# A change to a kernel

A Trainium2 kernel in raw Bass. Each change is traced through the code before it is run; then its result is given, and at the end why.

## The inputs

From the reference program:

~~~python
D_MODEL = 1024
BATCH = 1
SEQ = 512
DEPTH = 1
DEC_BATCH = 8
DEC_SEQ = 4
PAST_LEN = 2048
PAGE_SIZE = 128
HEAD_DIM = 64
ATTN_WIDTH = D_MODEL // 2
ATTN_HEADS = ATTN_WIDTH // HEAD_DIM
SSM_WIDTH = D_MODEL - ATTN_WIDTH
SSM_GROUP_CH = 16
SSM_GROUPS = SSM_WIDTH // SSM_GROUP_CH
SSM_STATE = 64
WINDOWS = (128, 512, 2048)
DILATIONS = (1, 4, 16)
MAX_WINDOW = 2048
N_BUCKETS = 32
MAX_EXACT = 16
BUCKET_MAX_DIST = 2048
N_EXPERT_GROUPS = 4
EXPERTS_PER_GROUP = 4
EXPERT_TOP_K = 2
D_EXPERT = 512
NORM_EPS = 1e-6
DT_MIN = 1e-3
DT_MAX = 1e-1
F32 = jnp.float32
kernel_name = "hymba_dilated_s5_hmoe_step"
~~~

The reference program's inputs, by name, type and shape:

~~~text
x_prompt: float32 [1, 512, 1024]
x_sample: float32 [8, 4, 1024]
c_prompt: float32 [1, 1024]
c_sample: float32 [8, 1024]
cache_k: float32 [1, 8, 2048, 8, 64]
cache_v: float32 [1, 8, 2048, 8, 64]
state_ssm_re: float32 [1, 8, 32, 64]
state_ssm_im: float32 [1, 8, 32, 64]
rel_bias: float32 [32, 8]
ada_w: float32 [1, 1024, 6144]
ada_b: float32 [1, 6144]
norm1_g: float32 [1, 1024]
w_in: float32 [1, 1024, 2048]
ssm_a_re: float32 [1, 32, 64]
ssm_a_im: float32 [1, 32, 64]
ssm_log_dt: float32 [1, 32]
ssm_b_re: float32 [1, 32, 64, 16]
ssm_b_im: float32 [1, 32, 64, 16]
ssm_c_re: float32 [1, 32, 16, 64]
ssm_c_im: float32 [1, 32, 16, 64]
ssm_d: float32 [1, 32, 16]
glu_a: float32 [1, 32, 16, 16]
glu_b: float32 [1, 32, 16, 16]
attn_out_g: float32 [1, 512]
ssm_out_g: float32 [1, 512]
w_out: float32 [1, 1024, 1024]
norm2_g: float32 [1, 1024]
router_g_w: float32 [1, 1024, 4]
router_g_b: float32 [1, 4]
router_e_w: float32 [1, 4, 1024, 4]
router_e_b: float32 [1, 4, 4]
w_gate: float32 [1, 4, 4, 1024, 512]
w_up: float32 [1, 4, 4, 1024, 512]
w_down: float32 [1, 4, 4, 512, 1024]
final_norm_g: float32 [1024]
~~~

## The kernel

This version passes the check below. Parts that the changes do not touch are left out, as marked.

~~~python
from contextlib import ExitStack
import numpy as np
import concourse.bass as bass
from concourse import mybir
F32 = mybir.dt.float32
U32 = mybir.dt.uint32
I32 = mybir.dt.int32
ALU = mybir.AluOpType
ACT = mybir.ActivationFunctionType
AX = mybir.AxisListType
P = 128
D = 1024
KD = D // P
SEQ = 512
NSEQ, TDEC = 8, 4
NS = NSEQ * TDEC
NTOK = SEQ + NS
HALF = NTOK // 2
TW = [P] * (SEQ // P) + [NS]
NT = len(TW)
QT = SEQ // P
ORDER3 = (0, 1, 2, QT, 3)
HEADS, DH = 8, 64
AW = HEADS * DH
NC = NSEQ + 1
PAST = 2048
WINDOWS, DILATIONS = (128, 512, 2048), (1, 4, 16)
BUCKETS, MAX_EXACT = 32, 16
GRP, GC, ST = 32, 16, 64
STT = GRP * ST // P
CH = 128
NG, EPG = 4, 4
NE = NG * EPG
FE = 512
EPS = 1e-6
EXTRA = 8
NTILE = NE + EXTRA
NEG = -1.0e30
CROWS = [r for r in range(PAST) if r >= PAST - WINDOWS[1] or r % DILATIONS[2] < TDEC]
CK = len(CROWS)
CB = CK // P
DK = CK + NS
SLOT = 4096
R1 = 4
R2 = 6
N_ADA, N_WIN = 12, 4
IT_ADA, IT_WIN = 0, N_ADA
IT_OH = IT_WIN + N_WIN
IT_KV = IT_OH + 1
IT_WO = IT_KV + 2 * NSEQ
N_ITEMS = IT_WO + 2
def _bucket(dist):
    d = np.maximum(dist, MAX_EXACT).astype(np.float32)
    log_part = MAX_EXACT + (np.log(d / np.float32(MAX_EXACT)) / np.float32(np.log(PAST / MAX_EXACT))
                            * np.float32(BUCKETS - MAX_EXACT)).astype(np.int32)
    return np.where(dist < MAX_EXACT, dist, np.minimum(log_part, BUCKETS - 1))
def _distance_rows(dist):
    n = np.zeros(dist.shape, np.int64)
    for w, r in zip(WINDOWS, DILATIONS):
        n += (dist >= 0) & (dist <= w) & (dist % r == 0)
    out = np.zeros((BUCKETS + 1,) + dist.shape, np.float32)
    b = _bucket(np.maximum(dist, 0))
    for i in range(BUCKETS):
        out[i] = (b == i) & (n > 0)
    out[BUCKETS] = np.where(n > 0, np.log(np.maximum(n, 1)), NEG)
    return out
# ... lines 67 to 100 left out
CONST, CCOL = _constants()
_dist0 = SEQ - 1 - np.arange(640)
OH_PROMPT = _distance_rows(_dist0)
# ... lines 104 to 106 left out
OH_DECODE = _distance_rows(np.concatenate([_cached, _new], axis=1)).reshape(BUCKETS + 1, TDEC * DK)
PC = {}
# ... lines 109 to 113 left out
NPAR = _at
class Order:
    def __init__(self, eng, sem, base=0):
        self.eng, self.sem, self.n = eng, sem, base
    def __call__(self, ins):
        ins.then_inc(self.sem, 1)
        self.n += 1
        self.eng.wait_ge(self.sem, self.n)
def build(nc, I, O):
    ctx = ExitStack()
    with ctx:
        _build(nc, I, O, ctx)
def _build(nc, I, O, ctx):
    B0 = 16512
    def at(name, shape, off, dt=F32):
        assert off % 32 == 0 and B0 + off + 4 * int(np.prod(shape[1:])) <= 229368, name
        return nc.alloc_sbuf_tensor_at(name, shape, dt, offset=B0 + off)
    def sem(name):
        return ctx.enter_context(nc.semaphore(name))
    RING, E, C, SM = 0, 65536, 98304, 98304 + 6656
    HT, QK, V, U = 106496, 123904, 141312, 151552
    TAB, W = 160256, 176640
# ... lines 136 to 144 left out
    NCC = CONST.shape[1]
    assert NCC * 4 <= 6656, NCC
    const = at("const", [P, NCC], C)
    def cst(name, rows=P):
        a, b = CCOL[name]
        return const[0:rows, a:b]
    sm_at = [SM]
    def small(name, cols, rows=P, dt=F32):
        t = at(name, [rows, cols], sm_at[0], dt)
        sm_at[0] += (4 * cols + 31) // 32 * 32
        assert sm_at[0] <= HT, name
        return t
# ... lines 157 to 217 left out
    def rt(name, shape, dt=F32):
        n = int(np.prod(shape[1:])) * 4
        if rt_at[0] <= W < rt_at[0] + n:
            rt_at[0] = W + 29440
        t = at(name, shape, rt_at[0], dt)
        rt_at[0] += (n + 31) // 32 * 32
        return t
    lg = rt("logits", [P, NT, 20])
    g4a, g4b, g4c = [rt(n, [P, NT, 4]) for n in ("g4a", "g4b", "g4c")]
    ghot = rt("ghot", [P, NT, 4])
# ... lines 228 to 254 left out
    ps = nc.alloc_psum_tensor("ps", [P, 8, 512], F32)
    mod_d = nc.dram_tensor("mod_d", [N_ADA, P, P], F32).ap()
    g_d = nc.dram_tensor("g_d", [HEADS, 640], F32).ap()
    h2_d = nc.dram_tensor("h2_d", [NTOK, D], F32).ap()
    y_d = nc.dram_tensor("y_d", [NTILE * P, D], F32).ap()
    made = {}
    def s(name):
        if name not in made:
            made[name] = sem("s_" + name)
        return made[name]
# ... lines 265 to 273 left out
    def mod_rows(n, first):
        return bass.AP(mod_d.tensor, 2 * first * P * P, [[0, P], [P * P, 2 * n], [32 * P, 4], [1, P]])
    def mod_rows_seq(n, first):
        return bass.AP(mod_d.tensor, P + 2 * first * P * P, [[P, NSEQ], [P * P, 2 * n], [32 * P, 4], [1, P]])
    def wait_item(eng, i):
        eng.wait_ge(rfull[i % R1], 16 * (i // R1 + 1))
# ... lines 280 to 295 left out
    def tok(j):
        return slice(j * P, j * P + TW[j])
# ... lines 298 to 379 left out
        def expert(e, u):
            for w, (name, k) in enumerate((("w_gate", KD), ("w_up", KD), ("w_down", FE // P))):
                yield (w, ering[3 * u + w][:, :].rearrange("p (k n) -> p k n", k=k),
                       I[name][bass.ds(e, 1)].rearrange("a (k p) n -> p (a k) n", p=P))
# ... lines 384 to 418 left out
        def mod_chunk(c):
            pool.wait_ge(s("adae"), c + 1)
            m = modsb[:, c, :]
            ins = pool.tensor_tensor(m, m, modrow[:, c, :], ALU.add)
            if c in (2, 3, 8, 9):
                o(ins)
                ins = pool.tensor_tensor(m, m, modrow[:, N_ADA + 2 * (c // 6) + c % 2, :], ALU.mult)
            ins.then_inc(s("modg"), 1)
# ... lines 427 to 496 left out
        def turned(out_re, out_im, cs, sn, b, tq):
            lr, li = gr[b][:, :, CH - 1], gi[b][:, :, CH - 1]
            pool.tensor_tensor(out_re[:, tq], lr, cs, ALU.mult)
            pool.tensor_tensor(ctmp[:, 0:4], li, sn, ALU.mult)
            pool.tensor_tensor(out_im[:, tq], lr, sn, ALU.mult)
            o(pool.tensor_tensor(ctmp[:, 4:8], li, cs, ALU.mult))
            pool.tensor_tensor(out_re[:, tq], out_re[:, tq], ctmp[:, 0:4], ALU.subtract)
            o(pool.tensor_tensor(out_im[:, tq], out_im[:, tq], ctmp[:, 4:8], ALU.add))
# ... lines 505 to 528 left out
        def gather(t):
            u = t % 2
            if t >= 2:
                pool.wait_ge(s("xgp"), t - 1)
                pool.wait_ge(s_xg[u], 16 * (t // 2))
            pool.indirect_dma_start(xg[:, u, :], None, h2_d, bass.IndirectOffsetOnAxis(ap=gidx[:, t:t + 1], axis=0))\
                .then_inc(s_xg[u], 16)
# ... lines 536 to 560 left out
        def f(out, in_, func, **kw):
            return nc.scalar.activation(out, in_, func, **kw)
        def root(a, b, w, width):
            return f(stat[0:w, 16 + a:16 + b], stat[0:w, a:b], ACT.Sqrt, scale=1.0 / width, bias=epst[0:w, :])
# ... lines 565 to 573 left out
        def mod_chunk(c):
            act.wait_ge(s("ada"), c + 1)
            f(modsb[:, c, :], ps[:, c % 2, 0:P], ACT.Copy, bias=1.0 if c in (2, 3, 8, 9) else 0.0)\
                .then_inc(s("adae"), 1)
            act.wait_ge(s("modg"), c + 1)
            act.dma_start(mod_d[c], modsb[:, c, :]).then_inc(s_modst[c // 4], 16)
# ... lines 580 to 634 left out
        def gelu_in(n, w):
            act.wait_ge(s("yread"), n + 1)
            f(y2[:, :, 0:w], yd[:, :, 0:w], ACT.Square, scale=float(np.sqrt(0.044715))).then_inc(s("ysq"), 1)
            act.wait_ge(s("gin"), n + 1)
            f(th[:, :, 0:w], y2[:, :, 0:w], ACT.Tanh, scale=float(np.sqrt(2.0 / np.pi))).then_inc(s("gth"), 1)
        def gelu_gate(n, w):
            act.wait_ge(s("glut"), n + 1)
            f(th[:, :, 0:w], ps[:, 3, 0:4 * w].rearrange("p (a b) -> p a b", a=4), ACT.Tanh, scale=0.25)\
                .then_inc(s("gate"), 1)
        def gelu_end(n, w, t0):
            act.wait_ge(s("gated"), n + 1)
            for q in range(4):
                f(mixT[:, 4 + q, t0:t0 + w], y2[:, q, 0:w], ACT.Copy, scale=gains[:, 8 + q:9 + q])
            f(yd[:, :, 0:w], y2[:, :, 0:w], ACT.Square, scale=0.25).then_inc(s("gsq"), 1)
        def dec_exp(g):
            act.wait_ge(s("dSm"), g + 1)
            f(dP[:, :], dP[:, :], ACT.Exp, bias=dstat[:, 4:5], accum_out=dstat[:, 5:6]).then_inc(s("dP"), 1)
        def dec_probs(g):
            act.wait_ge(s("dPt"), g + 1)
            if g:
                act.wait_ge(s("dOp"), 4 * g)
            f(dPT[:, 4:7, :], ps[:, 1, 0:3 * P].rearrange("p (a b) -> p a b", a=3), ACT.Copy)
            f(dPT[0:NS, 7, :], ps[0:NS, 1, 3 * P:4 * P], ACT.Copy).then_inc(s("dPta"), 1)
        def wo_a(p):
            act.wait_ge(s("woA"), p + 1)
            if p >= 2:
                act.wait_ge(s("x2"), p - 1)
            if ORDER3[p] < QT:
                ins = f(pt1[:, p % 2, :].rearrange("p (a b) -> p a b", a=2), ps[:, 0:2, :], ACT.Copy)
            else:
                ins = f(spread[:, :], ps[:, 0, 0:256], ACT.Copy)
            ins.then_inc(s("woa"), 1)
# ... lines 667 to 691 left out
        def h2T_half(p):
            j = ORDER3[p]
            act.wait_ge(s("hTp"), 2 * (NT + p) + 1)
            f(h2T[:, 0:4, tok(j)], ps[:, 6, 0:4 * TW[j]].rearrange("p (a b) -> p a b", a=4), ACT.Copy)\
                .then_inc(s("hTa"), 1)
# ... lines 697 to 722 left out
        def rows(t, u):
            act.wait_ge(s("xgp"), t + 1)
            f(xgT[:, u, 0:4, :], ps[:, 4, :].rearrange("p (a b) -> p a b", a=4), ACT.Copy).then_inc(s("xga"), 1)
        def gate(t, u):
            act.wait_ge(s("egate"), t + 1)
            f(a_t[:, u, :], ps[:, u, :], ACT.Tanh, scale=0.5).then_inc(s("eth"), 1)
        def hidden(t, u):
            act.wait_ge(s("aTp"), t + 1)
            f(aT[:, u, :, :], ps[:, u, :].rearrange("p (a b) -> p a b", a=4), ACT.Copy).then_inc(s("aTe"), 1)
        def finish(t, u, dst, waity):
            act.wait_ge(s("ey"), t + 1)
            if waity is not None:
                act.wait_ge(s_yst[u], waity)
            f(ysb[:, u, 0:512], ps[:, 6, :], ACT.Copy).then_inc(s("eya"), 1)
            act.wait_ge(s("eya"), t + 1)
            act.wait_ge(s("eyd"), t + 1)
            act.dma_start(dst, ysb[:, u, :]).then_inc(s_yst[u], 16)
        def y_tile(t):
            return y_d.rearrange("(t p) n -> t p n", p=P)[bass.ds(t, 1)].rearrange("t p n -> (t p) n")
# ... lines 742 to 778 left out
        def scale_first(j):
            w = TW[j]
            act.wait_ge(s_yg[j], 32)
            f(yg[0:w, j, 0, :], yg[0:w, j, 0, :], ACT.Copy, scale=w1[0:w, j:j + 1]).then_inc(s("yw"), 1)
        def last_root(j):
            w = TW[j]
            act.wait_ge(s("x3"), j + 1)
            f(ps[0:w, 0:2, :], x2[0:w, j, :].rearrange("p (a b) -> p a b", a=2), ACT.Square,
              accum_out=stat[0:w, j:j + 1]).then_inc(s("sq"), 1)
            act.wait_ge(s("sq"), 2 * NT + 3 + j)
            root(j, j + 1, w, D).then_inc(s("rt"), 1)
# ... lines 790 to 794 left out
    def _(dve):
# ... lines 796 to 854 left out
        def rstd(j, w, width, n):
            dve.wait_ge(s("sq"), n)
            dve.wait_ge(s("rt"), n)
            o(v.reciprocal(stat[0:w, 56 + j:57 + j], stat[0:w, 16 + j:17 + j]))
        def hT_half(j):
            w = TW[j]
            dve.wait_ge(s("hTp"), 2 * j + 2)
            v.tensor_copy(hT[:, 4:8, tok(j)], ps[:, 3 + 2 * (j % 2), 0:4 * w].rearrange("p (a b) -> p a b", a=4))\
                .then_inc(s("hTd"), 1)
        dve.wait_ge(s("bpad"), 1)
        for j in range(NT):
# ... lines 866 to 870 left out
            A = modP[:, 1, :] if j < QT else modS[:, 1, :]
# ... lines 872 to 877 left out
        def doubling(m):
# ... lines 879 to 884 left out
            C_, S_ = cosT[:, :, 0:m], sinT[:, :, 0:m]
# ... lines 886 to 901 left out
        def z_half(z):
            kind, c = divmod(z, 4)
            dve.wait_ge(s("z"), 2 * z + 2)
            dst = qkT[:, 4 * kind + c, HALF:NTOK] if kind < 2 else uT[:, c, HALF:NTOK]
            ts_(dst, ps[:, 6 + z % 2, 0:HALF], DH ** -0.5 if kind == 0 else 1.0, None, ALU.mult).then_inc(s("zd"), 1)
# ... lines 907 to 933 left out
        NST = HEADS * QT
        def row_max(st):
            h, qt = divmod(st, QT)
            b, m = st % 2, P * (qt + 1)
            dve.wait_ge(s("S"), st + 1)
            o(v.tensor_reduce(stat[:, 24 + b:25 + b], ps[:, b, 0:m], AX.X, ALU.max))
            ts_(stat[:, 26 + b:27 + b], stat[:, 24 + b:25 + b], -1.0, None, ALU.mult).then_inc(s("sm"), 1)
        def head_out(st):
            h, qt = divmod(st, QT)
            b = st % 2
            dve.wait_ge(s("P"), st + 1)
            v.reciprocal(stat[:, 30 + b:31 + b], stat[:, 28 + b:29 + b]).then_inc(s("rd"), 1)
            dve.wait_ge(s("rd"), st + 1)
            dve.wait_ge(s("pv"), st + 1)
            ts_(att[:, qt, DH * h:DH * (h + 1)], ps[:, 4 + qt, DH * h:DH * (h + 1)], stat[:, 30 + b:31 + b], None,
                ALU.mult).then_inc(s("att"), 1)
# ... lines 950 to 954 left out
        def att_out(j):
            w = TW[j]
            bank = 2 + j % 2 if j < QT else 5
            dve.wait_ge(s("attT"), j + 1)
            tt_(mixT[:, 0:4, tok(j)], ps[:, bank, 0:4 * w].rearrange("p (a b) -> p a b", a=4),
                gains[:, 4:8].unsqueeze(2).broadcast_to([P, 4, w]), ALU.mult).then_inc(s("attTe"), 1)
        def turn_in(i):
            q, b = i % 4, i % 2
            cs, sn = cosT[:, 4 * q:4 * q + 4, :], sinT[:, 4 * q:4 * q + 4, :]
            bre, bim = [ps[:, 5 + n, :].rearrange("p (a b) -> p a b", a=4) for n in range(2)]
            if i == 1:
                dve.wait_ge(s("kvst"), 48)
                dve.wait_ge(s("qbd"), 1)
            elif i == 0:
                dve.wait_ge(s("hout"), 1)
            else:
                dve.wait_ge(s("scan"), i - 1)
            dve.wait_ge(s("bu"), i + 1)
            tt_(xr[b][:, :, :], bre, cs, ALU.mult)
            tt_(ta[:, :, :], bim, sn, ALU.mult)
            tt_(xi[b][:, :, :], bim, cs, ALU.mult)
            tt_(tb[:, :, :], bre, sn, ALU.mult).then_inc(s("buread"), 1)
            dve.wait_ge(s("buread"), i + 1)
            tt_(xr[b][:, :, :], xr[b][:, :, :], ta[:, :, :], ALU.add)
            tt_(xi[b][:, :, :], xi[b][:, :, :], tb[:, :, :], ALU.subtract).then_inc(s("xadd"), 1)
        def scans(i):
            k, q = divmod(i, 4)
            b = i % 2
            dve.wait_ge(s("xadd"), i + 1)
            if i >= 2:
                dve.wait_ge(s("yp"), i)
            for r in range(4):
                t = 4 * q + r
                m = mag[:, t:t + 1].broadcast_to([P, CH])
                v.tensor_tensor_scan(gr[b][:, r, :], m, xr[b][:, r, :], 0.0 if k == 0 else car[:, t:t + 1],
                                     ALU.mult, ALU.add)
                ins = v.tensor_tensor_scan(gi[b][:, r, :], m, xi[b][:, r, :], 0.0 if k == 0 else cai[:, t:t + 1],
                                           ALU.mult, ALU.add)
            ins.then_inc(s("scan"), 1)
        def chunk(n):
            return (CH, CH * (n - 1)) if n else (NS, SEQ)
        def gelu_skip(n):
            w, t0 = chunk(n)
            dve.wait_ge(s("yp"), 4 * n + 1)
            for q in range(4):
                ins = stt(out=yd[:, q, 0:w], in0=uT[:, q, t0:t0 + w], scalar=gains[:, q:q + 1],
                          in1=ps[:, 7, w * q:w * (q + 1)], op0=ALU.mult, op1=ALU.add)
            ins.then_inc(s("yread"), 1)
        def gelu_cubic(n):
            w, t0 = chunk(n)
            dve.wait_ge(s("ysq"), n + 1)
            stt(out=y2[:, :, 0:w], in0=y2[:, :, 0:w], scalar=1.0, in1=yd[:, :, 0:w], op0=ALU.add, op1=ALU.mult)\
                .then_inc(s("gin"), 1)
        def gelu_out(n):
            w, t0 = chunk(n)
            dve.wait_ge(s("gth"), n + 1)
            stt(out=y2[:, :, 0:w], in0=th[:, :, 0:w], scalar=1.0, in1=yd[:, :, 0:w], op0=ALU.add, op1=ALU.mult)\
                .then_inc(s("gel"), 1)
        def gated(n):
            w, t0 = chunk(n)
            dve.wait_ge(s("gate"), n + 1)
            ga = ps[:, 2, 0:4 * w].rearrange("p (a b) -> p a b", a=4)
            stt(out=y2[:, :, 0:w], in0=th[:, :, 0:w], scalar=1.0, in1=ga, op0=ALU.add, op1=ALU.mult)\
                .then_inc(s("gated"), 1)
        def ssum(n):
            j = n - 1 if n else QT
            dve.wait_ge(s("ssp"), n + 1)
            v.tensor_copy(dstat[:, 8 + j:9 + j], ps[:, 2, 0:1]).then_inc(s("gluo"), 1)
        def dec_softmax(g):
            dve.wait_ge(s("dS"), 4 * (g + 1))
            if g == 0:
                dve.wait_ge(s("statest"), 16)
            if g:
                dve.wait_ge(s("dPt"), g)
            flat = ps[:, 0:2, :].rearrange("p a b -> p (a b)")
            o(v.tensor_tensor_reduce(out=dP[:, 0:CK], in0=flat[:, 0:CK], in1=dbias[:, 0:CK], scale=1.0,
                                     scalar=-3.0e38, op0=ALU.add, op1=ALU.max, accum_out=dstat[:, 0:1]))
            o(v.tensor_tensor_reduce(out=dP[:, CK:DK], in0=flat[:, CK:DK], in1=nbias[:, NS * g:NS * g + NS], scale=1.0,
                                     scalar=-3.0e38, op0=ALU.add, op1=ALU.max, accum_out=dstat[:, 1:2]))
            o(tt_(dstat[:, 2:3], dstat[:, 0:1], dstat[:, 1:2], ALU.max))
            ts_(dstat[:, 4:5], dstat[:, 2:3], -1.0, None, ALU.mult).then_inc(s("dSm"), 1)
        def dec_probs(g):
            dve.wait_ge(s("dP"), g + 1)
            o(v.reciprocal(dstat[:, 6:7], dstat[:, 5:6]))
            dve.wait_ge(s("dPt"), g + 1)
            if g:
                dve.wait_ge(s("dOp"), 4 * g)
            v.tensor_copy(dPT[:, 0:4, :], ps[:, 0, :].rearrange("p (a b) -> p a b", a=4)).then_inc(s("dPtd"), 1)
        def dec_out(g):
            dve.wait_ge(s("dOp"), 4 * (g + 1))
            stt(out=dO[:, g, :], in0=ps[:, 4, :], scalar=dstat[:, 6:7], in1=cst("headsel"),
                op0=ALU.mult, op1=ALU.mult).then_inc(s("dOe"), 1)
        dve.wait_ge(s("att"), NST)
        for i in range(16):
            n, part = divmod(i, 4)
            if i == 8:
                dec_out(0)
            if i == 4:
                dec_probs(0)
            turn_in(i)
            if i == 14:
                dec_probs(1)
            if i == 0:
                dve.wait_ge(s("rt"), NT + 1)
                o(v.reciprocal(stat[:, 56:56 + QT], stat[:, 16:16 + QT]))
                for j in range(QT):
                    ts_(att[:, j, :], att[:, j, :], stat[:, 56 + j:57 + j], None, ALU.mult).then_inc(s("attn"), 1)
            if part == 1:
                if n:
                    ssum(n - 1)
                gelu_skip(n)
            if part == 2:
                gelu_out(n)
            scans(i)
            if i == 0:
                for j in range(QT):
                    att_out(j)
            if part == 1:
                gelu_cubic(n)
            if part == 3:
                gated(n)
            if i in (2, 12):
                dec_softmax(i // 8)
        dec_out(1)
        ssum(3)
        gelu_skip(4)
        gelu_cubic(4)
        dve.wait_ge(s("attSp"), 1)
        v.tensor_copy(att[0:NS, QT, :], ps[0:NS, 4, :]).then_inc(s("attS"), 1)
        gelu_out(4)
        rstd(QT, NS, AW, NT + 2)
        ts_(att[0:NS, QT, :], att[0:NS, QT, :], stat[0:NS, 56 + QT:57 + QT], None, ALU.mult).then_inc(s("attn"), 1)
        att_out(QT)
        gated(4)
        ssum(4)
        dve.wait_ge(s("gluo"), NT)
        dve.wait_ge(s("ssrt"), 1)
        o(v.reciprocal(rssm[:, 0:NT], dstat[:, 24:24 + NT]))
        o(v.memset(lg[:, :, :], 0.0))
        dve.wait_ge(s("mod3"), 112)
        def join(p):
            j = ORDER3[p]
            w = TW[j]
            dve.wait_ge(s("woa"), p + 1)
            dve.wait_ge(s("woS"), p + 1)
            m3 = mod3P if j < QT else mod3S
            p1 = pt1[0:w, p % 2, :]
            a = p1.rearrange("p (a b) -> p a b", a=2)
            if j < QT:
                stt(out=a, in0=ps[:, 2:4, :], scalar=rssm[:, j:j + 1], in1=a, op0=ALU.mult, op1=ALU.add)\
                    .then_inc(s("wog"), 1)
                dve.wait_ge(s("wog"), p + 1)
            else:
                o(stt(out=spread[:, :], in0=ps[:, 2, 0:256], scalar=rssm[:, j:j + 1], in1=spread[:, :],
                      op0=ALU.mult, op1=ALU.add))
                for c in range(4):
                    ins = v.tensor_copy(p1[:, 256 * c:256 * (c + 1)], spread[32 * c:32 * c + 32, :])
                ins.then_inc(s("wog"), 1)
                dve.wait_ge(s("wog"), p + 1)
            o(tt_(p1, p1, m3[0:w, 0, :], ALU.mult))
            dve.wait_ge(s_x3[p % 2], 16 * (p // 2 + 1))
            tt_(x2[0:w, j, :], p1, xt3[0:w, p % 2, :], ALU.add).then_inc(s("x2"), 1)
        def h2T_half(p):
            j = ORDER3[p]
            dve.wait_ge(s("hTp"), 2 * (NT + p) + 2)
            v.tensor_copy(h2T[:, 4:8, tok(j)], ps[:, 7, 0:4 * TW[j]].rearrange("p (a b) -> p a b", a=4))\
                .then_inc(s("hTd"), 1)
        def keep_logits(p):
            j = ORDER3[p]
            dve.wait_ge(s("lg"), p + 1)
            o(v.tensor_copy(lg[0:TW[j], j, :], ps[0:TW[j], 4, 20 * j:20 * j + 20]))
        for p, j in enumerate(ORDER3):
            w = TW[j]
            m3 = mod3P if j < QT else mod3S
            join(p)
            if p:
                h2T_half(p - 1)
            rstd(j, w, D, NT + 3 + p)
            stt(out=h2[0:w, p % 2, :], in0=x2[0:w, j, :], scalar=stat[0:w, 56 + j:57 + j], in1=m3[0:w, 2, :],
                op0=ALU.mult, op1=ALU.mult).then_inc(s("hA"), 1)
            dve.wait_ge(s("hA"), NT + p + 1)
            tt_(h2[0:w, p % 2, :], h2[0:w, p % 2, :], m3[0:w, 1, :], ALU.add).then_inc(s("h"), 1)
            if p:
                keep_logits(p - 1)
        h2T_half(NT - 1)
        keep_logits(NT - 1)
        G = lg[:, :, 0:4]
        Lv = lg[:, :, 4:20].rearrange("p j (g e) -> p j g e", g=NG)
        b4 = lambda a: a[:, :].unsqueeze(2).broadcast_to([P, NT, 4])
        first = cst("first").unsqueeze(1).broadcast_to([P, NT, 4])
        def first_max(hot, vals, top, t1):
            o(v.tensor_reduce(top[:, :], vals, AX.X, ALU.max))
            o(tt_(t1[:, :, :], vals, b4(top), ALU.is_equal))
            o(tt_(t1[:, :, :], t1[:, :, :], first, ALU.mult))
            o(v.tensor_reduce(gmax[:, :], t1[:, :, :], AX.X, ALU.max))
            o(tt_(hot[:, :, :], t1[:, :, :], b4(gmax), ALU.is_equal))
        first_max(ghot, G, gsum, g4c)
        tt_(g4a[:, :, :], G, b4(gsum), ALU.subtract).then_inc(s("gexpin"), 1)
        o(tt_(ghot[:, :, :], ghot[:, :, :], b4(cst("valid")), ALU.mult))
        e44 = lambda a: a[:, :, :].rearrange("p j (g e) -> p j g e", g=NG)
        gh4 = ghot[:, :, :].unsqueeze(3).broadcast_to([P, NT, NG, EPG])
        o(tt_(e44(e16), Lv, gh4, ALU.mult))
        o(v.tensor_reduce(esel[:, :, :], e16[:, :, :].rearrange("p j (g e) -> p j e g", g=NG), AX.X, ALU.add))
        first_max(o1, esel[:, :, :], v1, g4c)
        o(stt(out=esel[:, :, :], in0=o1[:, :, :], scalar=NEG, in1=esel[:, :, :], op0=ALU.mult, op1=ALU.add))
        first_max(o2, esel[:, :, :], v2, g4c)
        tt_(v2[:, :], v2[:, :], v1[:, :], ALU.subtract).then_inc(s("gexpin"), 1)
        for k, o_ in enumerate((o1, o2)):
            tt_(E12[:, k, :, :].rearrange("p j (g e) -> p j g e", g=NG), gh4,
                o_[:, :, :].unsqueeze(2).broadcast_to([P, NT, NG, EPG]), ALU.mult).then_inc(s("e12"), 1)
        dve.wait_ge(s("e12"), 2)
        tt_(M[:, :, :], E12[:, 0, :, :], E12[:, 1, :, :], ALU.add).then_inc(s("rM"), 1)
        dve.wait_ge(s("gexp"), 1)
        o(v.tensor_reduce(gsum[:, :], g4b[:, :, :], AX.X, ALU.add))
        dve.wait_ge(s("gexp"), 2)
        o(ts_(w1[:, :], w2[:, :], 1.0, None, ALU.add))
        o(tt_(w1[:, :], w1[:, :], gsum[:, :], ALU.mult))
        o(v.reciprocal(w1[:, :], w1[:, :]))
        o(tt_(w2[:, :], w2[:, :], w1[:, :], ALU.mult))
        dve.wait_ge(s("posp"), 1)
        v.tensor_copy(pos[:, :, :], ps[:, 0, 0:NT * NE].rearrange("p (j e) -> p j e", j=NT))
        o(v.tensor_copy(cnt[:, :], ps[:, 1, 0:NE]))
        o(ts_(nx[:, :], cnt[:, :], float(P), None, ALU.is_gt))
        for i in range(2, -(-NTOK // P)):
            o(stt(out=nx[:, :], in0=cnt[:, :], scalar=float(P * i), in1=nx[:, :], op0=ALU.is_gt, op1=ALU.add))
        o(v.tensor_tensor_scan(xb[:, :], cst("ones")[:, 0:NE], nx[:, :], 0.0, ALU.mult, ALU.add))
        o(tt_(xb[:, :], xb[:, :], nx[:, :], ALU.subtract))
        o(stt(out=nx2[:, :], in0=xb[:, :], scalar=float(P), in1=cst("exbase"), op0=ALU.mult, op1=ALU.add))
        bj = lambda a: a[:, :].unsqueeze(1).broadcast_to([P, NT, NE])
        o(ts_(slot[:, :, :], pos[:, :, :], float(P), None, ALU.is_ge))
        o(tt_(slot[:, :, :], slot[:, :, :], bj(nx2), ALU.mult))
        o(tt_(slot[:, :, :], slot[:, :, :], pos[:, :, :], ALU.add))
        o(tt_(slot[:, :, :], slot[:, :, :], bj(cst("ebase")), ALU.add))
        tbb = cst("tbase").unsqueeze(1).broadcast_to([P, NT, NTILE])
        bt_ = lambda a: a[:, :].unsqueeze(2).broadcast_to([P, NT, NTILE])
        both = [P, 2, NT, NE]
        o(tt_(E12[:, :, :, :], E12[:, :, :, :], slot[:, :, :].unsqueeze(1).broadcast_to(both), ALU.mult))
        o(v.tensor_reduce(sl[:, :, :], E12[:, :, :, :], AX.X, ALU.add))
        kjt = [P, 2, NT, NTILE]
        per_tok = lambda a: a.unsqueeze(1).broadcast_to([P, 2, NT]).unsqueeze(3).broadcast_to(kjt)
        o(tt_(td[:, :, :, :], cst("tbase").unsqueeze(1).unsqueeze(1).broadcast_to(kjt),
              sl[:, :, :].unsqueeze(3).broadcast_to(kjt), ALU.subtract))
        o(ts_(tm[:, :, :, :], td[:, :, :, :], -float(P), None, ALU.is_gt))
        o(stt(out=tt[:, :, :, :], in0=td[:, :, :, :], scalar=0.0, in1=tm[:, :, :, :], op0=ALU.is_le, op1=ALU.mult))
        o(tt_(tm[:, :, :, :], tt[:, :, :, :], td[:, :, :, :], ALU.mult))
        tt_(tt[:, :, :, :], tt[:, :, :, :], per_tok(cst("tokv")), ALU.mult)
        o(v.tensor_reduce(ms[:, :, :], tm[:, :, :, :], AX.X, ALU.add))
        tt_(slot1h[:, :, :, :], cst("iotaneg").unsqueeze(1).unsqueeze(1).broadcast_to([P, 2, NT, P]),
            ms[:, :, :].unsqueeze(3).broadcast_to([P, 2, NT, P]), ALU.is_equal).then_inc(s("oneh"), 1)
        dve.wait_ge(s("idxp"), 1)
        v.tensor_copy(gidx[:, :], ps[:, 2, 0:NTILE]).then_inc(s("gidx"), 1)
        o(v.tensor_copy(sidx[:, :, :], sl[:, :, :]))
        be = lambda a: a[:, :].unsqueeze(1).broadcast_to([P, EXTRA, NE])
        jb = cst("jidx").unsqueeze(2).broadcast_to([P, EXTRA, NE])
        o(tt_(eid8[:, :, :], be(xb), jb, ALU.subtract))
        o(tt_(eid9[:, :, :], eid8[:, :, :], be(nx), ALU.add))
        o(ts_(eid9[:, :, :], eid9[:, :, :], 0.0, None, ALU.is_gt))
        o(stt(out=eid9[:, :, :], in0=eid8[:, :, :], scalar=0.0, in1=eid9[:, :, :], op0=ALU.is_le, op1=ALU.mult))
        o(tt_(eid9[:, :, :], eid9[:, :, :], be(cst("eidx")), ALU.mult))
        o(v.tensor_reduce(eid[:, :], eid9[:, :, :], AX.X, ALU.add))
        o(v.tensor_copy(eidi[:, :], eid[:, :]))
        o(v.tensor_reduce(xtot[:, :], nx[:, :], AX.X, ALU.add))
        o(ts_(eid[:, 0:EXTRA // 2], cst("jidx")[:, 0:EXTRA:2], xtot[:, 0:1], None, ALU.is_lt))
        o(v.tensor_reduce(xtot[:, :], eid[:, 0:EXTRA // 2], AX.X, ALU.add))
        v.tensor_copy(npair[:, :], xtot[:, :]).then_inc(s("eid"), 1)
        def rows(t, u):
            dve.wait_ge(s("xgp"), t + 1)
            v.tensor_copy(xgT[:, u, 4:8, :], ps[:, 5, :].rearrange("p (a b) -> p a b", a=4)).then_inc(s("xgd"), 1)
        def hidden(t, u):
            dve.wait_ge(s("eth"), t + 1)
            stt(out=a_s[:, u, :], in0=a_t[:, u, :], scalar=1.0, in1=ps[:, u, :], op0=ALU.add, op1=ALU.mult)\
                .then_inc(s("esilu"), 1)
            dve.wait_ge(s("esilu"), t + 1)
            dve.wait_ge(s("eup"), t + 1)
            stt(out=a_t[:, u, :], in0=a_s[:, u, :], scalar=0.5, in1=ps[:, 2 + u, :], op0=ALU.mult, op1=ALU.mult)\
                .then_inc(s("ahid"), 1)
        def finish(t, u, wait_store):
            dve.wait_ge(s("ey"), t + 1)
            if wait_store is not None:
                dve.wait_ge(s_yst[u], wait_store)
            v.tensor_copy(ysb[:, u, 512:1024], ps[:, 7, :]).then_inc(s("eyd"), 1)
        rows(0, 0)
        hidden(0, 0)
        rows(1, 1)
        for t in (1, 2):
            u = t % 2
            hidden(t, u)
            rows(t + 1, 1 - u)
            finish(t - 1, 1 - u, None)
        with dve.Fori(1, NE // 2 - 1) as i:
            for u in (1, 0):
                hidden(2 * i + (2 - u), u)
                rows(2 * i + (3 - u), 1 - u)
                finish(2 * i + (1 - u), 1 - u, 16 * i)
        hidden(NE - 1, 1)
        finish(NE - 2, 0, 16 * (NE // 2 - 1))
        finish(NE - 1, 1, 16 * (NE // 2 - 1))
        dve.wait_ge(s("eid"), 1)
        pairs = dve.value_load(npair[0:1, 0:1], min_val=0, max_val=EXTRA // 2)
        with dve.Fori(0, EXTRA // 2) as i:
            with dve.If(pairs > i):
                for u in range(2):
                    rows(2 * i + (NE + u), u)
                    if u:
                        hidden(2 * i + NE, 0)
                hidden(2 * i + (NE + 1), 1)
                for u in range(2):
                    finish(2 * i + (NE + u), u, 16 * i + 16 * (NE // 2))
        def weigh(j):
            w = TW[j]
            a, b = yg[0:w, j, 0, :], yg[0:w, j, 1, :]
            dve.wait_ge(s("yw"), j + 1)
            stt(out=a, in0=b, scalar=w2[0:w, j:j + 1], in1=a, op0=ALU.mult, op1=ALU.add).then_inc(s("ysum"), 1)
        def residual(j):
            w = TW[j]
            dve.wait_ge(s("ygate"), j + 1)
            tt_(x2[0:w, j, :], x2[0:w, j, :], yg[0:w, j, 0, :], ALU.add).then_inc(s("x3"), 1)
        def final_norm(j):
            w = TW[j]
            rstd(j, w, D, 2 * NT + 3 + j)
            stt(out=fo[0:w, j, :], in0=x2[0:w, j, :], scalar=stat[0:w, 56 + j:57 + j], in1=fgain[0:w, :],
                op0=ALU.mult, op1=ALU.mult).then_inc(s("fo"), 1)
        weigh(0)
        weigh(1)
        for j in range(NT):
            residual(j)
            if j + 2 < NT:
                weigh(j + 2)
            if j >= 1:
                final_norm(j - 1)
        final_norm(NT - 1)
    @block.tensor
    def _(pe):
        t_ = nc.tensor
        mm = t_.matmul
        ident = cst("ident")
        def tr(out, in_):
            n = in_.shape[0]
            return mm(out, lhsT=in_, rhs=ident[0:n, 0:n], start=True, stop=True, is_transpose=True)
        def ada(c):
            if c >= 2:
                pe.wait_ge(s("adae"), c - 1)
            wait_item(pe, IT_ADA + c)
            r = ring[(IT_ADA + c) % R1]
            for k in range(KD):
                for j in range(4):
                    ins = mm(ps[32 * j:32 * j + 32, c % 2, 0:P], cS[:, k, :],
                             r[:, 512 * k + P * j:512 * k + P * (j + 1)], start=k == 0, stop=k == KD - 1,
                             tile_position=(0, 32 * j))
            ins.then_inc(s("ada"), 1)
        def h_t(j):
            w = TW[j]
            pe.wait_ge(s("h"), j + 1)
            if j >= 2:
                pe.wait_ge(s("hTa"), j - 1)
                pe.wait_ge(s("hTd"), j - 1)
            for half in range(2):
                for c in range(4):
                    k = 4 * half + c
                    ins = tr(ps[:, 2 + 2 * (j % 2) + half, w * c:w * (c + 1)], hb[0:w, j % 2, P * k:P * (k + 1)])
                ins.then_inc(s("hTp"), 1)
# ... lines 1316 to 1392 left out
        NST = HEADS * QT
        pe.wait_ge(s("dbias"), 1)
        def scores(st):
            h, qt = divmod(st, QT)
            rows = slice(64 * (h % 2), 64 * (h % 2) + 64)
            if st >= 2:
                pe.wait_ge(s("P"), st - 1)
            m = P * (qt + 1)
            mm(ps[:, st % 2, 0:m], qkT[rows, h // 2, P * qt:m], qkT[rows, 4 + h // 2, 0:m], start=True, stop=False)
            pe.wait_ge(s_toep[h % 2], 16 * (h // 2 + 1))
            mm(ps[:, st % 2, 0:m], cst("flip"), toep[:, h % 2, SEQ - m:SEQ], start=False, stop=True)\
                .then_inc(s("S"), 1)
        def probs_t(st):
            qt = st % QT
            pe.wait_ge(s("P"), st + 1)
            if st >= 2:
                pe.wait_ge(s("ptr"), st - 1)
            for kt in range(qt + 1):
                ins = tr(ps[:, 2 + st % 2, P * kt:P * (kt + 1)], Sb[:, st % 2, P * kt:P * (kt + 1)])
            ins.then_inc(s("pt"), 1)
        def pv(st):
            h, qt = divmod(st, QT)
            pe.wait_ge(s("ptr"), st + 1)
            for kt in range(qt + 1):
                ins = mm(ps[:, 4 + qt, DH * h:DH * (h + 1)], PTs[:, st % 2, P * kt:P * (kt + 1)],
                         vrow[:, kt, DH * h:DH * (h + 1)], start=kt == 0, stop=kt == qt)
            ins.then_inc(s("pv"), 1)
# ... lines 1420 to 1428 left out
        def att_t(j):
            w = TW[j]
            pe.wait_ge(s("attn"), j + 1)
            if j >= 2:
                pe.wait_ge(s("attTe"), j - 1)
            bank = 2 + j % 2 if j < QT else 5
            for c in range(4):
                ins = tr(ps[:, bank, w * c:w * (c + 1)], att[0:w, j, P * c:P * (c + 1)])
            ins.then_inc(s("attT"), 1)
        pe.wait_ge(s("qbd"), 1)
        pe.wait_ge(s("att"), NST)
        def dec_keys(g, part):
            if part == 0 and g:
                pe.wait_ge(s("dSm"), g)
            for q in range(4):
                for n4 in range(4):
                    if part == 0 and q == 0:
                        wait_item(pe, IT_KV + 8 * g + n4)
                    rows = slice(32 * n4, 32 * n4 + 32)
                    r = ring[(IT_KV + n4) % R1]
                    c0, c1 = ((0, 512), (512, CK))[part]
                    mm(ps[rows, part, 0:c1 - c0], qbd[:, 4 * g + n4, q, :], r[:, CK * q + c0:CK * q + c1],
                       start=q == 0, stop=q == 3, tile_position=(0, 32 * n4))
            if part == 0:
                return
            for q in range(4):
                for n4 in range(4):
                    rows = slice(32 * n4, 32 * n4 + 32)
                    ins = mm(ps[rows, 1, CK - 512:DK - 512], qbd[:, 4 * g + n4, q, :], qkT[:, 4 + q, SEQ:NTOK],
                             start=q == 0, stop=q == 3, tile_position=(0, 32 * n4))
                    if q == 3:
                        ins.then_inc(s("dS"), 1)
        def dec_values(g, part):
            if part == 0:
                pe.wait_ge(s("dPtd"), g + 1)
                pe.wait_ge(s("dPta"), g + 1)
                if g:
                    pe.wait_ge(s("dOe"), g)
            for b in range(4) if part == 0 else range(4, CB):
                for n4 in range(4):
                    if b == 0:
                        wait_item(pe, IT_KV + 8 * g + 4 + n4)
                    rows = slice(32 * n4, 32 * n4 + 32)
                    mm(ps[rows, 4, :], dPT[:, b, rows], ring[(IT_KV + n4) % R1][:, AW * b:AW * (b + 1)],
                       start=b == 0, stop=False, tile_position=(0, 32 * n4))
            if part == 1:
                for n4 in range(4):
                    rows = slice(32 * n4, 32 * n4 + 32)
                    mm(ps[rows, 4, :], dPT[0:NS, CB, rows], vrow[0:NS, QT, :], start=False, stop=True,
                       tile_position=(0, 32 * n4)).then_inc(s("dOp"), 1)
        def dec_probs_t(g):
            pe.wait_ge(s("dP"), g + 1)
            for b in range(CB):
                tr(ps[:, b // 4, P * (b % 4):P * (b % 4 + 1)], dP[:, P * b:P * (b + 1)])
            tr(ps[0:NS, 1, 3 * P:4 * P], dP[:, CK:DK]).then_inc(s("dPt"), 1)
        def s5_in(i):
            k, q = divmod(i, 4)
            if i >= 1:
                pe.wait_ge(s("buread"), i)
            for n in range(2):
                for r_ in range(4):
                    ins = mm(ps[:, 5 + n, CH * r_:CH * (r_ + 1)], bt[n][:, 4 * q + r_, :],
                             uT[:, q, CH * k:CH * (k + 1)], start=True, stop=True)
            ins.then_inc(s("bu"), 1)
        def s5_out(i):
            k, q = divmod(i, 4)
            pe.wait_ge(s("hout"), i + 2)
            if q == 0:
                pe.wait_ge(s("yread"), k + 1)
            for n, (c, a) in enumerate(((ct[0], hr), (ctn, hi), (ct[1], gr), (ct[1], gi))):
                for r_ in range(4):
                    ins = mm(ps[32 * r_:32 * r_ + 32, 7, CH * q:CH * (q + 1)], c[:, 4 * q + r_, :],
                             a[i % 2][:, r_, :], start=n == 0, stop=n == 3, tile_position=(0, 32 * r_))
            ins.then_inc(s("yp"), 1)
        def s5_glu(n):
            w = CH if n else NS
            pe.wait_ge(s("gel"), n + 1)
            for a in range(2):
                for q in range(4):
                    ins = mm(ps[:, 2 + a, w * q:w * (q + 1)], glu[:, a, q, :], y2[:, q, 0:w], start=True, stop=True)
            ins.then_inc(s("glut"), 1)
        def s5_sum(n):
            w = CH if n else NS
            pe.wait_ge(s("gsq"), n + 1)
            for q in range(4):
                for c in range(1 if n else 4):
                    ins = mm(ps[32 * c:32 * c + w, 2, 0:1], yd[:, q, 0:w], cst("ones")[:, 0:1], start=q == 0,
                             stop=q == 3, **({} if n else {"tile_position": (0, 32 * c)}))
            ins.then_inc(s("ssp"), 1)
        pe.wait_ge(s("hout"), 1)
        hs = [a[0][:, :, :].rearrange("p a b -> p (a b)") for a in (hr, hi)]
        for q in range(4):
            for n, r_ in ((n, r_) for n in range(2) for r_ in range(4)):
                t = 4 * q + r_
                ins = mm(ps[32 * r_:32 * r_ + 32, 7, NS * q:NS * (q + 1)], ct[n][:, t, :], hs[n][:, NS * t:NS * (t + 1)],
                         start=n == 0, stop=n == 1, tile_position=(0, 32 * r_))
        ins.then_inc(s("yp"), 1)
        KEY_STEPS = {0: (0, 0), 1: (0, 1), 10: (1, 0), 11: (1, 1)}
        VALUE_STEPS = {5: (0, 0), 6: (0, 1), 14: (1, 0), 15: (1, 1)}
        for i in range(16):
            s5_in(i)
            if i == 2:
                pe.wait_ge(s("ctn"), 1)
            if i >= 2:
                s5_out(i - 2)
            if i == 3:
                pe.wait_ge(s("attTe"), QT)
                pe.wait_ge(s("glul"), 32)
            if i % 4 == 3:
                s5_glu(i // 4)
            if i in (3, 14):
                dec_probs_t(i // 8)
            if i in KEY_STEPS:
                dec_keys(*KEY_STEPS[i])
            if i in VALUE_STEPS:
                dec_values(*VALUE_STEPS[i])
            if i == 0:
                for j in range(QT):
                    att_t(j)
            elif i % 4 == 0:
                s5_sum(i // 4 - 1)
        def wo(p, half):
            j = ORDER3[p]
            if j == QT:
                pe.wait_ge(s("attTe"), NT)
            if p:
                pe.wait_ge((s("woa"), s("wog"))[half], p)
            if j == QT:
                for k in range(4 * half, 4 * half + 4):
                    for c in range(4):
                        r = ring[(IT_WO + c // 2) % R1]
                        c0 = 512 * k + 256 * (c % 2)
                        ins = mm(ps[32 * c:32 * c + 32, 2 * half, 0:256], mixT[:, k, tok(j)], r[:, c0:c0 + 256],
                                 start=k % 4 == 0, stop=k % 4 == 3, tile_position=(0, 32 * c))
                ins.then_inc((s("woA"), s("woS"))[half], 1)
                return
            for n in range(2):
                wait_item(pe, IT_WO + n)
                r = ring[(IT_WO + n) % R1]
                for k in range(4 * half, 4 * half + 4):
                    ins = mm(ps[:, 2 * half + n, :], mixT[:, k, tok(j)], r[:, 512 * k:512 * (k + 1)],
                             start=k % 4 == 0, stop=k % 4 == 3)
            ins.then_inc((s("woA"), s("woS"))[half], 1)
        pe.wait_ge(s("dSm"), 2)
        s5_out(14)
        s5_sum(3)
        s5_out(15)
        pe.wait_ge(s("dOe"), 2)
        for g in range(2):
            ins = mm(ps[0:NS, 4, :], cst("toksel")[:, NS * g:NS * (g + 1)], dO[:, g, :], start=g == 0, stop=g == 1)
        ins.then_inc(s("attSp"), 1)
        wo(0, 0)
        att_t(QT)
        s5_glu(4)
        s5_sum(4)
        pe.wait_ge(s("gluo"), NT)
        def h2_t(p):
            w = TW[ORDER3[p]]
            pe.wait_ge(s("h"), NT + p + 1)
            if p:
                pe.wait_ge(s("hTa"), NT + p)
                pe.wait_ge(s("hTd"), NT + p)
            for half in range(2):
                for c in range(4):
                    k = 4 * half + c
                    ins = tr(ps[:, 6 + half, w * c:w * (c + 1)], h2[0:w, p % 2, P * k:P * (k + 1)])
                ins.then_inc(s("hTp"), 1)
        def logits(p):
            j = ORDER3[p]
            w = TW[j]
            pe.wait_ge(s("hTa"), NT + p + 1)
            pe.wait_ge(s("hTd"), NT + p + 1)
            if p == 0:
                pe.wait_ge(s("mod3"), 112)
            out = ps[0:w, 4, 20 * j:20 * j + 20]
            mm(out, cst("ones", 1)[:, 0:w], rb[:, :], start=True, stop=False)
            for k in range(KD):
                ins = mm(out, h2T[:, k, tok(j)], rw[:, k, :], start=False, stop=k == KD - 1)
            ins.then_inc(s("lg"), 1)
        for p in range(NT):
            for half in range(2):
                if p or half:
                    wo(p, half)
            if p:
                h2_t(p - 1)
                logits(p - 1)
        h2_t(NT - 1)
        logits(NT - 1)
        pe.wait_ge(s("rM"), 1)
        Mf = M[:, :, :].rearrange("p j e -> p (j e)")
        mm(ps[:, 0, 0:NT * NE], cst("tri"), Mf, start=True, stop=False)
        for d in range(1, NT):
            mm(ps[:, 0, NE * d:NT * NE], cst("ones"), Mf[:, 0:NE * (NT - d)], start=False, stop=d == NT - 1)
        for j in range(NT):
            ins = mm(ps[:, 1, 0:NE], cst("ones"), M[:, j, :], start=j == 0, stop=j == NT - 1)
        ins.then_inc(s("posp"), 1)
        pe.wait_ge(s("oneh"), 1)
        for k in range(2):
            for j in range(NT):
                ins = mm(ps[:, 2, 0:NTILE], slot1h[:, k, j, :], tt[:, k, j, :], start=k + j == 0,
                         stop=(k, j) == (1, NT - 1))
        ins.then_inc(s("idxp"), 1)
        def rows_t(t, u, wait_gather):
            pe.wait_ge(s_xg[u], wait_gather)
            for c in range(KD):
                ins = tr(ps[:, 4 + c // 4, P * (c % 4):P * (c % 4 + 1)], xg[:, u, P * c:P * (c + 1)])
            ins.then_inc(s("xgp"), 1)
        def weights(w, u, turn):
            pe.wait_ge(efull[3 * u + w], 16 * turn)
            return ering[3 * u + w]
        def half_in(t, u, w, turn, old=True):
            if w == 0:
                pe.wait_ge(s("xga"), t + 1)
                pe.wait_ge(s("xgd"), t + 1)
                if old:
                    pe.wait_ge(s("aTe"), t - 1)
            r = weights(w, u, turn)
            for k in range(KD):
                ins = mm(ps[:, 2 * w + u, :], xgT[:, u, k, :], r[:, 512 * k:512 * (k + 1)],
                         start=k == 0, stop=k == KD - 1)
            ins.then_inc(s("egate") if w == 0 else s("eup"), 1)
        def hidden_t(t, u):
            pe.wait_ge(s("ahid"), t + 1)
            for c in range(4):
                ins = tr(ps[:, u, P * c:P * (c + 1)], a_t[:, u, P * c:P * (c + 1)])
            ins.then_inc(s("aTp"), 1)
        def down(t, u, turn, old=True):
            pe.wait_ge(s("aTe"), t + 1)
            if old:
                pe.wait_ge(s("eya"), t)
                pe.wait_ge(s("eyd"), t)
            r = weights(2, u, turn)
            for n in range(2):
                for c in range(4):
                    ins = mm(ps[:, 6 + n, :], aT[:, u, c, :], r[:, D * c + 512 * n:D * c + 512 * (n + 1)],
                             start=c == 0, stop=c == 3)
            ins.then_inc(s("ey"), 1)
        pe.wait_ge(s("gidx"), 1)
        rows_t(0, 0, 16)
        half_in(0, 0, 0, 1, old=False)
        half_in(0, 0, 1, 1)
        rows_t(1, 1, 16)
        for t in (1, 2):
            u = t % 2
            half_in(t, u, 0, 1 + t // 2, old=t >= 2)
            hidden_t(t - 1, 1 - u)
            half_in(t, u, 1, 1 + t // 2)
            rows_t(t + 1, 1 - u, 32)
            down(t - 1, 1 - u, 1, old=t >= 2)
        with pe.Fori(1, NE // 2 - 1) as i:
            for u in (1, 0):
                t = 2 * i + (2 - u)
                half_in(t, u, 0, i + (2 - u))
                hidden_t(2 * i + (1 - u), 1 - u)
                half_in(t, u, 1, i + (2 - u))
                rows_t(2 * i + (3 - u), 1 - u, 16 * i + 32)
                down(2 * i + (1 - u), 1 - u, i + 1)
        half_in(NE - 1, 1, 0, NE // 2)
        hidden_t(NE - 2, 0)
        half_in(NE - 1, 1, 1, NE // 2)
        down(NE - 2, 0, NE // 2)
        hidden_t(NE - 1, 1)
        down(NE - 1, 1, NE // 2)
        pe.wait_ge(s("eid"), 1)
        pairs = pe.value_load(npair[0:1, 0:1], min_val=0, max_val=EXTRA // 2)
        with pe.Fori(0, EXTRA // 2) as i:
            with pe.If(pairs > i):
                t, turn = 2 * i + NE, i + (NE // 2 + 1)
                rows_t(t, 0, 16 * i + 16 * (NE // 2 + 1))
                half_in(t, 0, 0, turn)
                half_in(t, 0, 1, turn)
                rows_t(t + 1, 1, 16 * i + 16 * (NE // 2 + 1))
                half_in(t + 1, 1, 0, turn)
                hidden_t(t, 0)
                half_in(t + 1, 1, 1, turn)
                down(t, 0, turn)
                hidden_t(t + 1, 1)
                down(t + 1, 1, turn)
def kernel(**inputs):
    import concourse.bacc as bacc
    from concourse.bass_utils import run_bass_kernel_spmd
    x = {k: np.asarray(v) for k, v in inputs.items()}
    nc = bacc.Bacc("TRN2", target_bir_lowering=False, num_devices=1)
    def state(a):
        return np.ascontiguousarray(a.reshape((STT, P) + a.shape[2:]).swapaxes(0, 1))
    def channel(a):
        return np.ascontiguousarray(a.reshape(4, P).T)
    def blocks(a, n):
        g, r, c = a.shape
        out = np.zeros((g // n, n, r, n, c), a.dtype)
        for i in range(n):
            out[:, i, :, i, :] = a.reshape(g // n, n, r, c)[:, i]
        return out.reshape(g // n, n * r, n * c)
    c_all = np.concatenate([x["c_prompt"], x["c_sample"]])
    par = [state(x["ssm_a_re"][0]), state(x["ssm_a_im"][0]),
           state(np.broadcast_to(x["ssm_log_dt"][0][:, None], (GRP, ST))),
           channel(x["ssm_d"][0].reshape(-1)), channel(x["attn_out_g"][0]), channel(x["ssm_out_g"][0]),
           state(x["ssm_b_re"][0]).reshape(P, -1), state(x["ssm_b_im"][0]).reshape(P, -1)]
    ck = x["cache_k"][0][:, CROWS]
    cv = x["cache_v"][0][:, CROWS]
    A = {
        "zero": np.zeros(D, np.float32),
        "const": CONST,
        "par": np.concatenate(par, axis=1),
        "cT": c_all.reshape(NC, KD, P).transpose(2, 1, 0),
        "tab33": np.concatenate([x["rel_bias"], np.ones((1, HEADS), np.float32)]),
        "oh_prompt": OH_PROMPT, "oh_decode": OH_DECODE,
        "ct_re": blocks(x["ssm_c_re"][0].transpose(0, 2, 1), 2).transpose(1, 0, 2),
        "ct_im": blocks(x["ssm_c_im"][0].transpose(0, 2, 1), 2).transpose(1, 0, 2),
        "glu_a": blocks(x["glu_a"][0], 8).transpose(1, 0, 2),
        "glu_b": blocks(x["glu_b"][0], 8).transpose(1, 0, 2),
        "ada_w": x["ada_w"][0],
        "modrow": np.concatenate([x[n][0].reshape(-1, 4, P) for n in ("ada_b", "norm1_g", "norm2_g")])
        .transpose(1, 0, 2).reshape(4, -1), "final_g": x["final_norm_g"],
        "w_in": x["w_in"][0], "w_out": x["w_out"][0],
        "x": np.concatenate([x["x_prompt"][0], x["x_sample"].reshape(NS, D)]),
        "cache_k": ck.reshape(NSEQ, CK, 4, P).transpose(0, 3, 2, 1).reshape(NSEQ, P, 4 * CK),
        "cache_v": cv.reshape(NSEQ, CB, P, AW).transpose(0, 2, 1, 3).reshape(NSEQ, P, CB * AW),
        "h0_re": state(x["state_ssm_re"][0].transpose(1, 2, 0)), "h0_im": state(x["state_ssm_im"][0].transpose(1, 2, 0)),
        "router_w": np.concatenate([x["router_g_w"][0], x["router_e_w"][0].transpose(1, 0, 2).reshape(D, NE)], axis=1)
        .reshape(KD, P, NG + NE).transpose(1, 0, 2),
        "router_b": np.concatenate([x["router_g_b"][0], x["router_e_b"][0].reshape(-1)])[None, :],
        "w_gate": x["w_gate"][0].reshape(NE, D, FE), "w_up": x["w_up"][0].reshape(NE, D, FE),
        "w_down": x["w_down"][0].reshape(NE, FE, D),
    }
    A = {k: np.ascontiguousarray(a) for k, a in A.items()}
    I = {k: nc.dram_tensor("in_" + k, a.shape, mybir.dt.from_np(a.dtype), kind="ExternalInput").ap()
         for k, a in A.items()}
    shapes = {"y": (NTOK, D), "kT": (AW, NTOK), "v": (NTOK, AW), "ssm_p": (P, 2, STT), "ssm_s": (P, 2 * STT * NSEQ)}
    O = {k: nc.dram_tensor("out_" + k, shp, F32, kind="ExternalOutput").ap() for k, shp in shapes.items()}
    build(nc, I, O)
    r = run_bass_kernel_spmd(nc, [{"in_" + k: a for k, a in A.items()}], core_ids=[0]).results[0]
    y, kT, v, sp, ss = (np.asarray(r["out_" + k]) for k in ("y", "kT", "v", "ssm_p", "ssm_s"))
    k = kT.T
    heads = lambda a, lead: np.ascontiguousarray(a.reshape(lead + (HEADS, DH)))
    sp = sp.transpose(1, 2, 0).reshape(2, 1, 1, GRP, ST)
    ss = ss.reshape(P, 2, STT, NSEQ).transpose(1, 3, 2, 0).reshape(2, 1, NSEQ, GRP, ST)
    c = np.ascontiguousarray
    return (c(y[:SEQ].reshape(1, SEQ, D)), c(y[SEQ:].reshape(NSEQ, TDEC, D)),
            heads(k[:SEQ], (1, 1, SEQ)), heads(v[:SEQ], (1, 1, SEQ)),
            heads(k[SEQ:], (1, NSEQ, TDEC)), heads(v[SEQ:], (1, NSEQ, TDEC)),
            c(sp[0]), c(sp[1]), c(ss[0]), c(ss[1]))
~~~

## The check

Each version is built for the chip and then run in the instruction-level simulator with its race detector on. The run must end, and the outputs must be finite and agree with the reference within bounds. A version can fail by a data race, a semaphore race, a deadlock, NaN or inf, wrong values, a read of memory that it has not written, or a refusal by the build. The simulator fills memory that was never written with NaN and refuses most reads of bytes that still belong to an earlier tile.

## Change 1, to the kernel above

~~~diff
--- before.py
+++ after.py
@@ -1134,8 +1134,9 @@
                 op0=ALU.mult, op1=ALU.mult).then_inc(s("hA"), 1)
             dve.wait_ge(s("hA"), NT + p + 1)
             tt_(h2[0:w, p % 2, :], h2[0:w, p % 2, :], m3[0:w, 1, :], ALU.add).then_inc(s("h"), 1)
-            if p:
-                keep_logits(p - 1)
+            if p >= 2:
+                keep_logits(p - 2)
+        keep_logits(NT - 2)
         h2T_half(NT - 1)
         keep_logits(NT - 1)
         G = lg[:, :, 0:4]
@@ -1611,7 +1612,9 @@
                     wo(p, half)
             if p:
                 h2_t(p - 1)
-                logits(p - 1)
+            if p >= 2:
+                logits(p - 2)
+        logits(NT - 2)
         h2_t(NT - 1)
         logits(NT - 1)
         pe.wait_ge(s("rM"), 1)
~~~

### Trace

1. Hunks, in order.
   - DVE loop: `keep_logits(p - 1)` under `if p` becomes `keep_logits(p - 2)` under `if p >= 2`. It reads PSUM bank 4, writes `lg`, and waits on `lg`.
   - DVE after the loop: a new `keep_logits(NT - 2)` stands before `h2T_half(NT - 1)`.
   - PE loop: `logits(p - 1)` becomes `logits(p - 2)` for p >= 2. It reads `h2T` and `rw`, writes bank 4, and increments `lg`.
   - PE after the loop: a new `logits(NT - 2)` stands before `h2_t(NT - 1)`.

2. Is each tile still processed once? NT = 5. Loop trips p=2,3,4 give indices 0,1,2, then 3 and 4 follow, on both engines. `lg` ends at 5, and each `dve.wait_ge(s("lg"), p + 1)` matches its own logits. Coverage is intact.

3. Does a cycle arise? At PE trip 2, `wo(2,·)` needs woa and wog 2, and the wog comes from `join(1)`. `h2_t(1)` needs h = 5+2, from DVE trip 1. `logits(0)` needs hTd 6, from `h2T_half(0)` in DVE trip 1. DVE trip 2 then waits for lg 1 only after `join(2)` and `h2T_half(1)`, whose inputs PE issued before or at the same trip. Trip 4 is the same with indices 2 and 3.

4. Tail: DVE `keep_logits(3)` waits lg 4. PE `logits(3)` needs hTa and hTd 9. DVE `h2T_half(3)` ran in trip 4, before this wait. The ACT half needs only hTp 17, from `h2_t(3)`. The ACT loop's call order is left out, but old and new `h2_t(4)` need the same hTa 9. The printed lines form no cycle.

5. Is `h2T` still valid for the later read? `h2T[:, 0:4, tok(j)]` and `h2T[:, 4:8, tok(j)]` use separate token columns per j, so later tiles do not overwrite it. `h2[0:w, p % 2]` is read by `h2_t`, whose position relative to `wo` is unchanged.

6. Does `start=True` of a later logits group destroy an unread earlier one in bank 4? Tile j uses columns 20j to 20j+19. The Trainium skill's PSUM page states that the first matmul clears bits and not data, so finished values at other columns survive. Every group closes before the next starts on PE. The values hold.

7. Can PE write bank 4 while DVE reads it? In the old code, `logits(q)` waited hTd NT+q+1, from `h2T_half(q)` in DVE trip q+1. `keep_logits(q-1)` stood in trip q, before it, and its `o(...)` waited for completion. That one wait kept the read ahead of the write.

8. In the new code `keep_logits(q-1)` stands in DVE trip q+1, behind `h2T_half(q)`. The hTd value that releases `logits(q)` is thus incremented before the read. Other waits PE meets before `logits(q)`, taking q=1 at PE trip 3:
   - `wo(3,1)` needs wog 3, from `join(2)`, the start of DVE trip 2.
   - `wo(3,0)` needs woa 3, from ACT `wo_a(2)`.
   - `h2_t(2)` needs h 8, from the addition in DVE trip 2.
   - `keep_logits(0)` follows that addition in DVE trip 2.
   No printed wait covers the read of `ps[0:128, 4, 0:20]` before PE writes `ps[0:128, 4, 20:40]`. The eight transposes of `h2_t(2)` give distance in time and no order.

9. Tail case: `logits(3)` follows `logits(2)` directly on PE and waits only hTa and hTd 9. DVE trip 4 runs `h2T_half(3)`, `rstd`, the `hA` op, the `h` op, then `keep_logits(2)`, which is released by lg 3. `ORDER3[2]` = 2 reads columns 40 to 59, while `ORDER3[3]` = 4 writes columns 80 to 99 on partitions 0 to 31. Both touch bank 4, quadrant 0. `lg` 3 fires when `logits(2)` ends, and `logits(3)` may be running from then on. Here even the transposes do not stand between them.

10. Do disjoint columns excuse this? The PSUM page says a TensorE write and a VectorE read of one bank and quadrant at once raise `PSUM_COLLISION`, disjoint columns included, and asks for semaphores by bank and quadrant.

11. `logits(4)` against `keep_logits(3)`: `logits(4)` needs hTd 10 from `h2T_half(4)`, which follows the completed `keep_logits(3)`. This pair is closed.

12. Weighing: counts, values and progress hold. The bank 4 pairs for q=1, 2 and 3 have no ordering, and a detector keyed on order and bank should report one, first at q=1. Simulated timing may keep the accesses apart, which leaves some chance of a pass if only real overlap or equal bytes count. The forecast is a bank conflict between `logits` and `keep_logits`.

Verdict before the run: it fails with a data race (chance of passing: 24 in 100).

### Result

The version failed with a data race.

~~~text
PsumBankConflict: PSUM bank conflict (core 0): PE WRITE(ps) and the earlier DVE READ(ps) both use PSUM bank 4, partitions 0-31, and nothing orders them: the earlier instruction is DVE instruction #612 and engine PE is only synchronized with DVE instructions through #611.
Prior Instruction I-2859 : DVE TensorCopy wait:S[s_lg]>=1 out=[dt.float32@logits_149_set:[[100, 128], [1, 20]]] in=[dt.float32@ps_set+2048:[[4096, 128], [1, 20]]]  update:S[s_dve_order]++1
Current Instruction I-5345 :  PE Matmult wait:S[s_hTd]>=7 out=[dt.float32@ps_set+2068:[[4096, 128], [1, 20]]] in=[dt.float32@rb_148_set:[[20, 1], [1, 20]], dt.float32@const_76_set+384:[[1374, 1], [1, 128]]] start_tensor_calc=True stop_tensor_calc=False tile_size=(32, 128) tile_position=(0, 0) 
~~~

## Trying a fix

Step 8 found this: PE's `rb` matmul of `logits(1)` writes bank 4 behind `s_hTd` >= 7, with only DVE #611 covered, while #612 is `keep_logits(0)`. This repair signals each completed read to the next group, including steps 8 and 9's later pairs.

~~~diff
--- before.py
+++ after.py
@@ -1123,5 +1123,6 @@
             j = ORDER3[p]
             dve.wait_ge(s("lg"), p + 1)
-            o(v.tensor_copy(lg[0:TW[j], j, :], ps[0:TW[j], 4, 20 * j:20 * j + 20]))
+            v.tensor_copy(lg[0:TW[j], j, :], ps[0:TW[j], 4, 20 * j:20 * j + 20]).then_inc(s("lgread"), 1)
+            dve.wait_ge(s("lgread"), p + 1)
         for p, j in enumerate(ORDER3):
             w = TW[j]
@@ -1602,4 +1603,6 @@
             if p == 0:
                 pe.wait_ge(s("mod3"), 112)
+            if p:
+                pe.wait_ge(s("lgread"), p)
             out = ps[0:w, 4, 20 * j:20 * j + 20]
             mm(out, cst("ones", 1)[:, 0:w], rb[:, :], start=True, stop=False)
~~~

`logits(p)` now starts after `keep_logits(p - 1)` has finished, for p = 1 to 4, so every bank 4 pair is ordered. The awaited read needs only `lg` = p and transposes that PE issued earlier, so the printed lines form no cycle. The own wait on `lgread` replaces the one inside `o`. The risks are one more semaphore and the ACT order in left-out lines; both look small. Chance of passing: 91 in 100.

The patched version passed the check.

The run confirms that the `lgread` waits order the bank 4 reads and writes and close no cycle; the patched version was not run on a chip. It cures the fault and keeps the later calls. PE gives up starting `logits(p)` before `keep_logits(p - 1)` ends; at p = 4, `hTd` 10 already gave that order. "needs only `lg` = p and transposes" is false: that read also follows a `join` and an `rstd`, hence ACT's `rt`.

## Why change 1 failed

The deciding rule comes from the Trainium skill's PSUM page: two engines in one bank and quadrant need an order, even at disjoint columns. Before the change, `keep_logits(0)` finished in DVE trip 1, ahead of `h2T_half(1)`, so PE's wait on `hTd` covered the read.

On a chip, by that page, a real overlap raises `PSUM_COLLISION` and corrupts the read. Whether these two overlap in time on hardware is not run.

The trace in hindsight. The forecast was right. Step 8 decided it by setting the waits that PE meets against the place of `keep_logits(0)`, and step 10 supplied the bank rule; both hold. The result settles the doubt in step 12: the detector reports disjoint columns in one bank, and first at q=1. The failing run did not reach the pairs at q=2 and q=3, including the tail case of step 9; the patched version orders them with `lgread`. Step 4 rested partly on the left-out order of the ACT loop, and the patched version, which keeps that order of calls, ran to the end.

To carry over. When a PSUM read is delayed by a loop trip, find which semaphore wait used to place it before the next write to that bank and quadrant, and check that the increment behind that wait, or behind another wait that the writer meets before the write, comes after the read; disjoint columns of one bank and quadrant do not separate TensorE from VectorE.
